# A change to a kernel

A Trainium2 kernel in Tile. Each change is traced through the code before it is run; then its result is given, and at the end why.

## The inputs

From the reference program:

~~~python
D_MODEL = 2048
BATCH = 1
SEQ = 256
DEPTH = 1
ATTN_WIDTH = D_MODEL // 2
ATTN_HEAD_DIM = 128
ATTN_HEADS = ATTN_WIDTH // ATTN_HEAD_DIM
DILATED_BRANCHES = ((128, 1), (512, 4), (2048, 16))
ROPE_THETA = 500000.0
ROPE_DIM = ATTN_HEAD_DIM // 4
HG_WIDTH = D_MODEL - ATTN_WIDTH
HG_EXPAND = 128
HG_HEADS = HG_WIDTH // HG_EXPAND
HG_CHUNK = 64
MIX_WIDTH = ATTN_WIDTH + HG_WIDTH
IN_COLS = 3 * ATTN_WIDTH + 4 * HG_WIDTH
D_FF = 4 * D_MODEL
N_MOD = 6
EPS = 1e-6
N_MIXERS = 3
SB_HEADS = 16
SB_HEAD_DIM = D_MODEL // SB_HEADS
SB_WIDTH = SB_HEADS * SB_HEAD_DIM
Q_BLOCK = 128
GM_CHUNK = 128
GM_GROUPS = 16
GM_WIDTH = D_MODEL
GM_GROUP_DIM = GM_WIDTH // GM_GROUPS
SSD_INNER = 2 * D_MODEL
SSD_HEAD_DIM = 64
SSD_HEADS = SSD_INNER // SSD_HEAD_DIM
SSD_GROUPS = 8
SSD_HPG = SSD_HEADS // SSD_GROUPS
SSD_STATE = 128
SSD_CONV = 4
SSD_CHUNK = 128
SSD_CONV_DIM = SSD_INNER + 2 * SSD_GROUPS * SSD_STATE
SSD_PROJ = SSD_INNER + SSD_CONV_DIM + SSD_HEADS
def setup_inputs(seed=0):
    out = dict(first_inputs(seed))
    for name, value in second_inputs(seed + 1).items():
        if name != "x":
            out[name + "_2"] = value
    return out
def setup_inputs(seed=0):
    import zlib
    import numpy as np
    out = dict(_drawn_inputs(seed))
    spreads = {}
    factors = {'norm1_w': 4.108,
     'q_norm_w': 8.0,
     'k_norm_w': 8.0,
     'attn_out_norm_w': 4.353,
     'hg_lb_logits': 6.899,
     'hg_norm_w': 6.569,
     'norm_mix_g_2': 4.396,
     'norm_mlp_g_2': 3.654,
     'sb_q_norm_g_2': 8.0,
     'sb_k_norm_g_2': 8.0}
    for name, (base, spread) in spreads.items():
        noise = np.random.default_rng([zlib.crc32(name.encode()), seed]).standard_normal(out[name].shape)
        drawn = base * np.exp(spread * noise) if base else spread * noise
        out[name] = __import__('jax').numpy.asarray(drawn.astype(out[name].dtype))
    for name, factor in factors.items():
        out[name] = (out[name] * factor).astype(out[name].dtype)
    return out
~~~

## The kernel

This version passes the check below.

~~~python
import math
from contextlib import ExitStack
import numpy as np
import concourse.bass as bass
import concourse.tile as tile
from concourse import mybir
from concourse._compat import with_exitstack
F32 = mybir.dt.float32
F32R = mybir.dt.float32r
I32 = mybir.dt.int32
U8 = mybir.dt.uint8
AF = mybir.ActivationFunctionType
ALU = mybir.AluOpType
AX = mybir.AxisListType
P = 128
T = 256
D = 2048
NK = D // P
DH = 128
EPS = 1e-6
NEG = -1.0e30
KC = 2
C_N1, C_N2, C_MIX, C_MLP, C_AO, C_LB = 0, 16, 32, 48, 64, 72
C_Q, C_K, C_HG, C_SQ, C_SK = 88, 89, 90, 91, 92
C_ALL = 93
PIECES = (25600.0, 134.0, 1.921875, 0.005126953125, 1.621246337890625e-05,
          4.190951585769653e-08, 8.822098607197404e-11, 9.325873406851315e-14)
TWO_PI = (6.28125, 0.0019350051879882812, 3.019813448190689e-07)
ROUND = 12582912.0
@with_exitstack
def kernel_body(ctx: ExitStack, tc: tile.TileContext, I: dict, out: bass.AP, dbg=None):
    nc = tc.nc
    V, S, G, TE = nc.vector, nc.scalar, nc.gpsimd, nc.tensor
    cp = ctx.enter_context(tc.tile_pool(name="cp", bufs=1))
    xp = ctx.enter_context(tc.tile_pool(name="xp", bufs=1))
    wp = ctx.enter_context(tc.tile_pool(name="wp", bufs=HL))
    tp = ctx.enter_context(tc.tile_pool(name="tp", bufs=WT))
    sp = ctx.enter_context(tc.tile_pool(name="sp", bufs=4))
    ap = ctx.enter_context(tc.tile_pool(name="ap", bufs=4))
    psA = ctx.enter_context(tc.tile_pool(name="psA", bufs=4, space=bass.MemoryType.PSUM))
    psB = ctx.enter_context(tc.tile_pool(name="psB", bufs=4, space=bass.MemoryType.PSUM))
    def big():
        return tp.tile([P, 1024], F32, tag="w", name="w")
    def bank():
        return psB.tile([P, 512], F32, tag="ps", name="ps")
    def small(n, dt=F32):
        return sp.tile([P, n], dt, tag=f"s{n}", name=f"s{n}")
    def const(name, shape, dt=F32, tag=None):
        t = cp.tile(shape, dt, tag=tag or "c_" + name, name="c_" + name)
        nc.sync.dma_start(out=t, in_=I["const_" + name])
        return t
    def tap(name, t):
        if dbg is not None and name in dbg:
            nc.sync.dma_start(out=dbg[name], in_=t)
    ident = cp.tile([P, P], F32, name="ident")
    crow = big()[0:NK, 0:P]
    nc.sync.dma_start(out=crow, in_=I["c"].rearrange("a (k p) -> (a k) p", p=P))
    nc.scalar.dma_start(out=ident, in_=I["const_ident"])
    ones = cp.tile([P, P], F32, name="ones")
    V.memset(ones, 1.0)
    def logexp(after=None):
        if after is None:
            S.preload_act_table_set("natural_log_exp_and_others")
        else:
            with tc.issue_after(after.ins):
                S.preload_act_table_set("natural_log_exp_and_others")
    logexp()
    csil = cp.tile([P, NK], F32, name="csil")
    ps = bank()
    TE.transpose(ps[:, :NK], crow, ident[:NK, :NK])
    ctmp = small(NK)
    S.activation(ctmp, ps[:, :NK], AF.Exp, scale=-1.0)
    V.tensor_scalar(ctmp, ctmp, 1.0, None, ALU.add)
    V.reciprocal(ctmp, ctmp)
    V.tensor_tensor(csil, ps[:, :NK], ctmp, ALU.mult)
    x = xp.tile([P, 2, D], F32, name="x")
    cols = cp.tile([P, C_ALL], F32, name="cols")
    bcols = cp.tile([P, 6 * NK], F32, name="bcols")
    def col(at, k):
        return cols[:, at + k : at + k + 1]
    def x_input():
        for t in range(2):
            nc.sync.dma_start(out=x[:, t, :], in_=I["x"][0, t * P : (t + 1) * P, :])
    rows = big()[:, 0 : 2 * P]
    def small_loads():
        yield nc.sync.dma_start(out=rows[0 : 6 * NK, P : 2 * P], in_=I["b_ada"].rearrange("a (k p) -> (a k) p", p=P))
        for at, n, src in (
            (C_N1, 16, I["norm1_w"]), (C_N2, 16, I["norm2_w"]), (C_MIX, 16, I["norm_mix_g_2"]),
            (C_MLP, 16, I["norm_mlp_g_2"]), (C_AO, 8, I["attn_out_norm_w"]),
            (C_LB, 16, I["hg_lb_logits"]), (C_Q, 1, I["q_norm_w"]), (C_K, 1, I["k_norm_w"]),
            (C_HG, 1, I["hg_norm_w"]), (C_SQ, 1, I["sb_q_norm_g_2"]), (C_SK, 1, I["sb_k_norm_g_2"]),
        ):
            yield nc.sync.dma_start(out=rows[at : at + n, 0:P], in_=src.rearrange("a (k p) -> (a k) p", p=P))
    def small_columns():
        ps = bank()
        TE.transpose(ps[:, :C_ALL], rows[:C_ALL, 0:P], ident[:C_ALL, :C_ALL])
        TE.transpose(ps[:, P : P + 6 * NK], rows[: 6 * NK, P : 2 * P], ident[: 6 * NK, : 6 * NK])
        V.tensor_copy(cols, ps[:, :C_ALL])
        V.tensor_copy(bcols, ps[:, P : P + 6 * NK])
    def ada_steps(sec, done, halves=(0, 1), bias=False):
        for h in halves:
            acc = ap.tile([P, 1024], F32, tag="ada", name="ada")
            c = sec * D + h * 1024
            if bias:
                G.memset(acc, 0.0)
                nc.scalar.dma_start(out=acc[0:1, :], in_=I["b_ada"][0:1, c : c + 1024])
            for k in range(NK):
                w = wp.tile([P, 1024], F32, tag="raw", name="raw", bufs=RAW)
                nc.sync.dma_start(out=w, in_=I["w_ada"][0, k * P : (k + 1) * P, c : c + 1024])
                if k or bias:
                    V.scalar_tensor_tensor(acc, w, csil[:, k : k + 1], acc, ALU.mult, ALU.add)
                else:
                    V.tensor_scalar(acc, w, csil[:, k : k + 1], None, ALU.mult)
                yield
            done(acc, h)
    def sum_cols(res, acc, sec, k0, n):
        pt = bank()
        for j in range(n):
            TE.matmul(pt[:, j : j + 1], acc[:, j * P : (j + 1) * P], ones[:, 0:1], start=True, stop=True)
        V.tensor_tensor(res[:, k0 : k0 + n], pt[:, 0:n], bcols[:, sec * NK + k0 : sec * NK + k0 + n], ALU.add)
    done2 = []
    def ada_cols(res, sec, half=None):
        def done(acc, h):
            sum_cols(res, acc, sec, 8 * h, 8)
            if half is not None:
                half.append(h)
        return done
    def ada_rows(acc, h):
        for p in range(2):
            c = slice(p * 512, (p + 1) * 512)
            ps = bank()
            TE.matmul(ps, ones, acc[:, c], start=True, stop=True)
            S.copy(acc[:, c], ps)
        gates.append(acc)
    def gate_cols(i, b):
        return gates[2 * i + b // 2][:, (b % 2) * 512 : (b % 2 + 1) * 512]
    gates = []
    mod_scale = cp.tile([P, NK], F32, name="mod_scale")
    mod_shift = cp.tile([P, NK], F32, name="mod_shift")
    mod_a = cp.tile([P, NK], F32, name="mod_a")
    def ada_gain(at, k0=0, k1=NK):
        V.scalar_tensor_tensor(mod_a[:, k0:k1], mod_scale[:, k0:k1], 1.0, cols[:, at + k0 : at + k1],
                               ALU.add, ALU.mult)
    def rsqrt(ss, n, scale):
        m = small(n)
        V.tensor_scalar(m, ss, scale, EPS, ALU.mult, ALU.add)
        y = small(n)
        S.activation(y, m, AF.Ln)
        S.activation(y, y, AF.Exp, scale=-0.5)
        u = small(n)
        V.tensor_tensor(u, y, y, ALU.mult)
        V.scalar_tensor_tensor(u, u, -0.5, m, ALU.mult, ALU.mult)
        V.scalar_tensor_tensor(y, u, 1.5, y, ALU.add, ALU.mult)
        return y
    ada_queue, side_queue = [], []
    rate = {"ada": 0.0, "side": 0.0}
    due = {"ada": 0.0, "side": 0.0}
    def step(queue):
        while queue:
            try:
                next(queue[0])
                return
            except StopIteration:
                queue.pop(0)
    def ada_tick():
        step(ada_queue)
    def tick():
        for name, queue in (("ada", ada_queue), ("side", side_queue)):
            due[name] += rate[name]
            while due[name] >= 1.0:
                due[name] -= 1.0
                step(queue)
    def drain(queue):
        while queue:
            step(queue)
    def chunk(w, r0, c0):
        raw = wp.tile([P, KC, 512], F32, tag="raw", name="raw", bufs=RAW)
        nc.sync.dma_start(
            out=raw, in_=w[r0 : r0 + KC * P, c0 : c0 + 512].rearrange("(j p) n -> p j n", p=P)
        )
        hi = wp.tile([P, KC, 512], F32R, tag="hi", name="hi")
        lo = wp.tile([P, KC, 512], F32R, tag="lo", name="lo")
        with tc.high_priority(offset=AHEAD):
            S.copy(hi, raw)
            V.tensor_tensor(lo, raw, hi.bitcast(F32), ALU.subtract)
        return hi, lo
    def banks2():
        return [psA.tile([P, 512], F32, tag="acc", name="acc") for _ in range(2)]
    def gemm(xh, xl, w, r0, c0, accs, kr=(0, NK), first=True, last=True):
        for k0 in range(kr[0], kr[1], KC):
            hi, lo = chunk(w, r0 + k0 * P, c0)
            for t in range(2):
                for j in range(KC):
                    k = k0 + j
                    a, b = xh[:, k, t * P : (t + 1) * P], xl[:, k, t * P : (t + 1) * P]
                    TE.matmul(accs[t], a, hi[:, j, :], start=first and k == kr[0], stop=False, skip_group_check=True)
                    TE.matmul(accs[t], a, lo[:, j, :], start=False, stop=False, skip_group_check=True)
                    TE.matmul(accs[t], b, hi[:, j, :], start=False, stop=last and k == kr[1] - 1, skip_group_check=True)
            tick()
    def gemm_t(xh, xl, w, r0, c0, accs, kr=(0, NK), first=True, last=True):
        for k0 in range(kr[0], kr[1], KC):
            hi, lo = chunk(w, r0 + k0 * P, c0)
            for m in range(4):
                o = accs[m // 2][:, (m % 2) * T : (m % 2 + 1) * T]
                for j in range(KC):
                    k = k0 + j
                    a, b = hi[:, j, m * P : (m + 1) * P], lo[:, j, m * P : (m + 1) * P]
                    TE.matmul(o, a, xh[:, k, :], start=first and k == kr[0] and m % 2 == 0, stop=False, skip_group_check=True)
                    TE.matmul(o, a, xl[:, k, :], start=False, stop=False, skip_group_check=True)
                    TE.matmul(o, b, xh[:, k, :], start=False, stop=last and k == kr[1] - 1, skip_group_check=True)
            tick()
    def transposes(dst, src):
        TE.transpose(dst, src, ident)
    def split_cols(ps, yh, yl, k, g):
        for j in range(2):
            p = ps[:, j * T : (j + 1) * T]
            S.activation(yh[:, k + j, :], p, AF.Copy, scale=col(g, k + j))
            V.scalar_tensor_tensor(
                yl[:, k + j, :], p, col(g, k + j), yh[:, k + j, :].bitcast(F32), ALU.mult, ALU.subtract
            )
    def block_transposed(b, src=None):
        if src is None:
            src = [x[:, t, b * 512 : (b + 1) * 512] for t in range(2)]
        for h in range(2):
            ps = bank()
            for j in range(2):
                k = 2 * h + j
                for t in range(2):
                    transposes(ps[:, j * T + t * P : j * T + (t + 1) * P], src[t][:, k * P : (k + 1) * P])
            yield 4 * b + 2 * h, ps
    def block_sumsq(b, ss):
        for t in range(2):
            j = big()
            S.activation(
                j[:, 0:512], x[:, t, b * 512 : (b + 1) * 512], AF.Square,
                accum_out=ss[:, t * 4 + b : t * 4 + b + 1],
            )
    def row_rsqrt(ss):
        s2 = small(2)
        V.tensor_reduce(s2, ss.rearrange("p (t b) -> p t b", t=2), AX.X, ALU.add)
        return rsqrt(s2, 2, 1.0 / D)
    def block_raw(b, src=None):
        t = big()
        for k, ps in block_transposed(b, src):
            S.copy(t[:, (k % 4) * T : (k % 4 + 2) * T], ps)
        return t
    def norm_full(ss):
        r = row_rsqrt(ss)
        d = big()[:, 0:T]
        ps = bank()
        for t in range(2):
            V.tensor_scalar(d[:, t * P : (t + 1) * P], ident, r[:, t : t + 1], None, ALU.mult)
            TE.matmul(ps[:, t * P : (t + 1) * P], ones, d[:, t * P : (t + 1) * P], start=True, stop=True)
        rb = cp.tile([P, T], F32, tag="rb", name="rb")
        S.copy(rb, ps[:, 0:T])
        return rb
    def norm_apply(raws, rb, yh, yl, ks=range(NK)):
        for k in ks:
            y = raws[k // 4][:, (k % 4) * T : (k % 4 + 1) * T]
            V.scalar_tensor_tensor(y, y, mod_a[:, k : k + 1], rb, ALU.mult, ALU.mult)
            S.activation(yh[:, k, :], y, AF.Identity, bias=mod_shift[:, k : k + 1])
            V.scalar_tensor_tensor(
                yl[:, k, :], y, mod_shift[:, k : k + 1], yh[:, k, :].bitcast(F32), ALU.add, ALU.subtract
            )
    def pair(name):
        return [xp.tile([P, NK, T], F32R, tag=f"{name}{i}", name=f"{name}{i}") for i in range(2)]
    def head_norm(accs, r=None):
        ss = small(8)
        for t in range(2):
            for h in range(4):
                S.activation(sp.tile([P, P], F32, tag="junk", name="junk", bufs=2), accs[t][:, h * DH : (h + 1) * DH], AF.Square,
                             scale=1.0 if r is None else r[:, t : t + 1], accum_out=ss[:, t * 4 + h : t * 4 + h + 1])
        rr = rsqrt(ss, 8, 1.0 / DH)
        if r is not None:
            V.tensor_tensor(rr.rearrange("p (t h) -> p t h", t=2), rr.rearrange("p (t h) -> p t h", t=2),
                            r.unsqueeze(2).to_broadcast([P, 2, 4]), ALU.mult)
        y = big()
        for t in range(2):
            for h in range(4):
                S.activation(y[:, t * 512 + h * DH : t * 512 + (h + 1) * DH], accs[t][:, h * DH : (h + 1) * DH],
                             AF.Copy, scale=rr[:, t * 4 + h : t * 4 + h + 1])
        return y
    def heads_transposed(y, g):
        r = big()
        for h in range(2):
            ps = bank()
            for j in range(2):
                for t in range(2):
                    k = 2 * h + j
                    transposes(ps[:, j * T + t * P : j * T + (t + 1) * P],
                               y[:, t * 512 + k * P : t * 512 + (k + 1) * P])
            S.activation(r[:, h * 512 : (h + 1) * 512], ps, AF.Copy, scale=g)
        return r
    def scores(qT, kT, h):
        ps = bank()
        q, k = qT[:, h * T : (h + 1) * T], kT[:, h * T : (h + 1) * T]
        TE.matmul(ps[:, 0:P], q[:, 0:P], k[:, 0:P], start=True, stop=True)
        TE.matmul(ps[:, P : 3 * P], q[:, P:T], k, start=True, stop=True)
        return ps
    def probs_transposed(p):
        ps = bank()
        for i in range(3):
            transposes(ps[:, i * P : (i + 1) * P], p[:, i * P : (i + 1) * P])
        return ps
    xT = pair("xT")
    raws = []
    def first_norm():
        ss = small(8)
        for b in range(4):
            block_sumsq(b, ss)
        r = row_rsqrt(ss)
        for b in range(4):
            y = big()
            for t in range(2):
                S.activation(y[:, t * 512 : (t + 1) * 512], x[:, t, b * 512 : (b + 1) * 512], AF.Copy,
                             scale=r[:, t : t + 1])
            raws.append(block_raw(b, [y[:, t * 512 : (t + 1) * 512] for t in range(2)]))
    ready = []
    def first_scale(k0, k1):
        for k in range(k0, k1):
            y = raws[k // 4][:, (k % 4) * T : (k % 4 + 1) * T]
            S.activation(y, y, AF.Copy, scale=mod_a[:, k : k + 1])
    def first_apply(k0, k1):
        for k in range(k0, k1):
            y = raws[k // 4][:, (k % 4) * T : (k % 4 + 1) * T]
            S.activation(xT[0][:, k, :], y, AF.Identity, bias=mod_shift[:, k : k + 1])
            V.scalar_tensor_tensor(
                xT[1][:, k, :], y, mod_shift[:, k : k + 1], xT[0][:, k, :].bitcast(F32), ALU.add, ALU.subtract
            )
    def ada_first():
        for g, (k0, k1) in enumerate(GROUPS):
            n = (k1 - k0) * P
            kk = 1024 // n
            acc = big()
            for i, (sec, res) in enumerate(((1, mod_scale), (0, mod_shift))):
                a = acc[:, i * 512 : i * 512 + n]
                c = sec * D + k0 * P
                for k in range(0, NK, kk):
                    if (k // kk) % 2:
                        w = wp.tile([P, kk, n], F32, tag="raw", name="raw", bufs=RAW)
                    else:
                        w = ap.tile([P, kk, n], F32, tag="ada", name="ada")
                    nc.sync.dma_start(
                        out=w,
                        in_=I["w_ada"][0, k * P : (k + kk) * P, c : c + n].rearrange("(j p) n -> p j n", p=P),
                    )
                    for j in range(kk):
                        cc = csil[:, k + j : k + j + 1]
                        if k + j == 0:
                            V.tensor_scalar(a, w[:, j, :], cc, None, ALU.mult)
                        else:
                            V.scalar_tensor_tensor(a, w[:, j, :], cc, a, ALU.mult, ALU.add)
                    yield
                with tc.high_priority(offset=COLS):
                    sum_cols(res, a, sec, k0, k1 - k0)
                    if i == 0:
                        ada_gain(C_N1, k0, k1)
                        first_scale(k0, k1)
                    else:
                        first_apply(k0, k1)
            ready.append(g)
    ada_queue.append(ada_first())
    ada_queue.append(ada_steps(2, ada_rows, bias=True))
    for h in range(2):
        ada_queue.append(ada_steps(4, ada_cols(mod_scale, 4), [h]))
        ada_queue.append(ada_steps(3, ada_cols(mod_shift, 3, done2), [h]))
    for _ in range(XAT):
        ada_tick()
    x_input()
    first_norm()
    for i, _ in enumerate(small_loads()):
        if i % 2 and i < 2 * (SMALL - XAT):
            ada_tick()
    small_columns()
    w_in = I["w_in"][0]
    AQ, AK, AV, GQ, GF, GI, GG = (1024 * i for i in range(7))
    early = [(gemm_t, GF), (gemm_t, GQ), (gemm, GI), (gemm_t, GF + 512), (gemm_t, GQ + 512), (gemm, GI + 512),
             (gemm, AQ), (gemm, AK)]
    held = [xp.tile([P, 8, 512], F32, tag=f"yT{i}", name=f"held{i}") for i in range(2)]
    kept = {}
    for i, (_, c0) in enumerate(early):
        kept[c0] = [held[i // 4][:, (i % 4) * 2 + j, :] for j in range(2)]
    def seed(accs, kept):
        for a, o in zip(accs, kept):
            S.copy(a, o)
    rate["ada"] = EARLY
    for g, kr in enumerate(GROUPS[:-1]):
        while len(ready) <= g:
            ada_tick()
        for f, c0 in early:
            accs = banks2()
            if g:
                seed(accs, kept[c0])
            f(*xT, w_in, 0, c0, accs, kr=kr, first=g == 0)
            for o, a in zip(kept[c0], accs):
                S.copy(o, a)
    while len(ready) < len(GROUPS):
        ada_tick()
    posi = small(2, I32)
    for t in range(2):
        nc.sync.dma_start(out=posi[:, t : t + 1], in_=I["positions"][0, t * P : (t + 1) * P].unsqueeze(1))
    posf = sp.tile([P, 2], F32, tag="posf", name="posf", bufs=1)
    V.tensor_copy(posf, posi)
    invf = const("invf", [P, 16])
    cs = cp.tile([P, 2, 16], F32, name="cs")
    sn = cp.tile([P, 2, 16], F32, name="sn")
    ang, m, n, tmp, na = (sp.tile([P, 32], F32, tag="rope", name="rope", bufs=5) for _ in range(5))
    def rnd(o, a, scale):
        V.tensor_scalar(o, a, scale, ROUND, ALU.mult, ALU.add)
        V.tensor_scalar(o, o, -ROUND, None, ALU.add)
    def minus(o, a, c):
        V.tensor_scalar(tmp, a, c, None, ALU.mult)
        V.tensor_tensor(o, o, tmp, ALU.subtract)
    for t in range(2):
        V.tensor_scalar(ang[:, t * 16 : (t + 1) * 16], invf, posf[:, t : t + 1], None, ALU.mult)
    rnd(m, ang, 1.0 / (2 * math.pi * 4096))
    for c in PIECES[0:3]:
        minus(ang, m, c)
    rnd(na, ang, 1.0 / (2 * math.pi))
    minus(ang, na, TWO_PI[0])
    for c in PIECES[3:5]:
        minus(ang, m, c)
        rnd(n, ang, 1.0 / (2 * math.pi))
        minus(ang, n, TWO_PI[0])
        V.tensor_tensor(na, na, n, ALU.add)
    for c in TWO_PI[1:]:
        minus(ang, na, c)
    for c in PIECES[5:]:
        minus(ang, m, c)
    rnd(n, ang, 1.0 / (2 * math.pi))
    for c in TWO_PI:
        minus(ang, n, c)
    V.tensor_scalar(ang, ang, math.pi * (1 - 1e-7), -math.pi * (1 - 1e-7), ALU.min, ALU.max)
    S.activation(sn.rearrange("p t f -> p (t f)"), ang, AF.Sin)
    logexp(S.activation(tmp, ang, AF.Sin, scale=0.5))
    V.tensor_tensor(tmp, tmp, tmp, ALU.mult)
    V.tensor_scalar(cs.rearrange("p t f -> p (t f)"), tmp, -2.0, 1.0, ALU.mult, ALU.add)
    def rotation(name, at, scale):
        w = cp.tile([P, 32], F32, name="bc_" + name)
        nc.sync.dma_start(out=w, in_=I[name][:, 0:32].to_broadcast([P, 32]))
        rot = cp.tile([P, 4, 2, 16], F32, name="rot_" + name)
        for i, (z, o) in enumerate(((cs, 0), (sn, 16), (cs, 16), (sn, 0))):
            V.tensor_tensor(rot[:, i], z, w[:, o : o + 16].unsqueeze(1).to_broadcast([P, 2, 16]), ALU.mult)
        c = cp.tile([P, 1], F32, name="col_" + name)
        V.tensor_copy(c, col(at, 0))
        V.memset(c[0:32, :], 1.0)
        V.tensor_scalar(c, c, scale, None, ALU.mult)
        return rot, c
    qrot, qcol = rotation("q_norm_w", C_Q, DH ** -0.5)
    krot, kcol = rotation("k_norm_w", C_K, 1.0)
    dil_add = const("dil_add", [P, 3 * P], tag="add")
    lvl = cp.tile([P, 8, P], U8, name="lvl")
    lvi = tp.tile([P, 8, P], I32, tag="w", name="w")
    nc.sync.dma_start(out=lvi, in_=I["const_lvl"])
    V.tensor_copy(lvl, lvi)
    lb = cp.tile([P, 8], F32, name="lb")
    omlb = cp.tile([P, 8], F32, name="omlb")
    l0, l1 = cols[:, C_LB : C_LB + 8], cols[:, C_LB + 8 : C_LB + 16]
    mx, e0, e1 = small(8), small(8), small(8)
    V.tensor_tensor(mx, l0, l1, ALU.max)
    V.tensor_tensor(e0, l0, mx, ALU.subtract)
    V.tensor_tensor(e1, l1, mx, ALU.subtract)
    S.activation(e0, e0, AF.Exp)
    S.activation(e1, e1, AF.Exp)
    V.tensor_tensor(e1, e0, e1, ALU.add)
    V.reciprocal(e1, e1)
    V.tensor_tensor(lb, e0, e1, ALU.mult)
    V.tensor_scalar(omlb, lb, -1.0, 1.0, ALU.mult, ALU.add)
    def project(f, c0):
        accs = banks2()
        if c0 not in kept:
            f(*xT, w_in, 0, c0, accs)
            return accs
        seed(accs, kept[c0])
        f(*xT, w_in, 0, c0, accs, kr=GROUPS[-1], first=False)
        return accs
    def win(c0):
        return project(gemm, c0)
    def win_t(c0):
        return project(gemm_t, c0)
    def values(accs, r=None, scale=1.0):
        v = big()
        for t in range(2):
            if r is None:
                S.activation(v[:, t * 512 : (t + 1) * 512], accs[t], AF.Copy, scale=scale)
            else:
                S.activation(v[:, t * 512 : (t + 1) * 512], accs[t], AF.Copy, scale=r[:, t : t + 1])
        return v
    def act_of(accs, func):
        e = big()
        for i in range(2):
            ins = S.activation(e[:, i * 512 : (i + 1) * 512], accs[i], func)
        logexp(ins)
        return e
    def gates_of(g):
        f = act_of(win_t(GF + 512 * g), AF.Sigmoid)
        for h in range(4):
            c = f[:, h * T : (h + 1) * T]
            S.activation(c, c, AF.Identity, scale=omlb[:, 4 * g + h : 4 * g + h + 1],
                         bias=lb[:, 4 * g + h : 4 * g + h + 1])
        return f
    def hgrn(f, q, v, res):
        K = big()
        S.activation(K, f, AF.Identity, scale=-1.0, bias=1.0)
        Q = big()
        V.tensor_tensor(Q, q, f, ALU.mult)
        aT = big()
        G.memset(aT, 0.0)
        a3 = aT.rearrange("p (a b) -> p a b", a=8)
        yield
        def level(i, qq):
            n = P if i == 7 else P // 2
            for half in range(2):
                ps = bank()
                for j in range(4):
                    c = slice((half * 4 + j) * P, (half * 4 + j + 1) * P)
                    o = ps[:, j * n : (j + 1) * n]
                    m = qq[:, c]
                    if i < 7:
                        m = m.rearrange("p (n two h) -> p n two h", two=2, h=1 << i)[:, :, 1, :]
                        o = o.rearrange("p (n h) -> p n h", h=1 << i)
                    TE.matmul(o, K[:, c], m, start=True, stop=True)
                d3 = a3[:, half * 4 : half * 4 + 4, :]
                if i in (5, 6):
                    hh = 1 << i
                    p4 = ps[:, 0 : 4 * n].rearrange("p (a n h) -> p a n h", a=4, h=hh)
                    for u in range(0, P, 2 * hh):
                        S.copy(d3[u : u + hh, :, u + hh : u + 2 * hh], p4[u : u + hh, :, u // (2 * hh), :])
                elif i == 7:
                    V.copy_predicated(d3, lvl[:, i : i + 1, :].to_broadcast([P, 4, P]),
                                      ps.rearrange("p (a b) -> p a b", a=4))
                else:
                    hh = 1 << i
                    p4 = ps[:, 0 : 4 * n].rearrange("p (a n h) -> p a n h", a=4, h=hh)
                    mk = lvl[:, i, :].rearrange("p (n two h) -> p n two h", two=2, h=hh)[:, :, 1, :]
                    d5 = d3.rearrange("p a (n two h) -> p a n two h", two=2, h=hh)[:, :, :, 1, :]
                    V.copy_predicated(d5, mk.unsqueeze(1).to_broadcast([P, 4, n // hh, hh]), p4)
        level(7, q)
        yield
        gt = big()
        gate, at = f, 0
        for i in range(7):
            hh = 1 << i
            n = 1024 // (2 * hh)
            level(i, Q)
            yield
            k4 = K.rearrange("p (n two h) -> p n two h", two=2, h=hh)
            q4 = Q.rearrange("p (n two h) -> p n two h", two=2, h=hh)
            g3 = gate.rearrange("p (n two) -> p n two", two=2)
            V.tensor_tensor(k4[:, :, 0, :], k4[:, :, 0, :], g3[:, :, 1:2].to_broadcast([P, n, hh]), ALU.mult)
            V.tensor_tensor(q4[:, :, 1, :], q4[:, :, 1, :], g3[:, :, 0:1].to_broadcast([P, n, hh]), ALU.mult)
            if i < 6:
                up = gt[:, at : at + n]
                V.tensor_tensor(up, g3[:, :, 0], g3[:, :, 1], ALU.mult)
                gate, at = up, at + n
            yield
        psc = bank()
        for h in range(4):
            TE.matmul(psc[:, h * P : (h + 1) * P], K[:, h * T : h * T + P], Q[:, h * T + P : (h + 1) * T],
                      start=True, stop=True)
        aC = big()[:, 0:512]
        S.copy(aC, psc)
        yield
        os = [bank(), bank()]
        for h in range(4):
            d = slice(h * DH, (h + 1) * DH)
            TE.matmul(os[0][:, d], aT[:, 2 * h * P : (2 * h + 1) * P], v[:, d], start=True, stop=True)
            TE.matmul(os[1][:, d], aC[:, d], v[:, d], start=True, stop=False)
            TE.matmul(os[1][:, d], aT[:, (2 * h + 1) * P : (2 * h + 2) * P], v[:, 512 + h * DH : 512 + (h + 1) * DH],
                      start=False, stop=True)
        res.append(head_norm(os))
        yield
    def hgrn_out(e, ho, g):
        o = ho[g]
        V.tensor_tensor(o, o, e, ALU.mult)
        yield
        for h in range(2):
            ps = bank()
            for j in range(2):
                for t in range(2):
                    k = 2 * h + j
                    transposes(ps[:, j * T + t * P : j * T + (t + 1) * P],
                               o[:, t * 512 + k * P : t * 512 + (k + 1) * P])
            k = 8 + 4 * g + 2 * h
            pv = ps.rearrange("p (a b) -> p a b", a=2)
            S.activation(mT[0][:, k : k + 2, :], pv, AF.Copy, scale=col(C_HG, 0))
            V.scalar_tensor_tensor(mT[1][:, k : k + 2, :], pv, col(C_HG, 0), mT[0][:, k : k + 2, :].bitcast(F32),
                                   ALU.mult, ALU.subtract)
            yield
    def rope(y, rot):
        v = y.rearrange("p (t h d) -> p t h d", t=2, h=4)
        a, b = v[:, :, :, 0:16], v[:, :, :, 16:32]
        ca, sb, cb, sa = (rot[:, i].unsqueeze(2).to_broadcast([P, 2, 4, 16]) for i in range(4))
        t = big()
        t1, t2, t3, t4 = (t[:, i * 128 : (i + 1) * 128].rearrange("p (t h d) -> p t h d", t=2, h=4) for i in range(4))
        V.tensor_tensor(t1, a, ca, ALU.mult)
        V.tensor_tensor(t2, b, sb, ALU.mult)
        V.tensor_tensor(t3, b, cb, ALU.mult)
        V.tensor_tensor(t4, a, sa, ALU.mult)
        V.tensor_tensor(a, t1, t2, ALU.subtract)
        V.tensor_tensor(b, t3, t4, ALU.add)
    def rotated(y, rot, c):
        rope(y, rot)
        yield
        return heads_transposed(y, c)
    def attention(g, yq, yk, v, at):
        qT = yield from rotated(yq, qrot, qcol)
        yield
        kT = yield from rotated(yk, krot, kcol)
        yield
        for pr in range(2):
            s = big()[:, 0:768]
            for j in range(2):
                ps = scores(qT, kT, 2 * pr + j)
                V.tensor_tensor(s[:, j * 384 : (j + 1) * 384], ps[:, 0:384], dil_add, ALU.add)
            s3 = s.rearrange("p (h s) -> p h s", h=2)
            yield
            nm = small(4)
            V.tensor_reduce(nm[:, 0:2], s3[:, :, 0:P], AX.X, ALU.max, negate=True)
            V.tensor_reduce(nm[:, 2:4], s3[:, :, P : 3 * P], AX.X, ALU.max, negate=True)
            l = small(4)
            for j in range(2):
                S.activation(s3[:, j, 0:P], s3[:, j, 0:P], AF.Exp, bias=nm[:, j : j + 1],
                             accum_out=l[:, j : j + 1])
                S.activation(s3[:, j, P : 3 * P], s3[:, j, P : 3 * P], AF.Exp, bias=nm[:, 2 + j : 3 + j],
                             accum_out=l[:, 2 + j : 3 + j])
            rl = small(4)
            V.reciprocal(rl, l)
            yield
            po = bank()
            pT = big()
            for j in range(2):
                h = 2 * pr + j
                ps = probs_transposed(s3[:, j, :])
                p = pT[:, j * 384 : (j + 1) * 384]
                S.copy(p, ps[:, 0:384])
                v0, v1 = v[:, h * DH : (h + 1) * DH], v[:, 512 + h * DH : 512 + (h + 1) * DH]
                TE.matmul(po[:, j * P : (j + 1) * P], p[:, 0:P], v0, start=True, stop=True)
                TE.matmul(po[:, T + j * P : T + (j + 1) * P], p[:, P : 2 * P], v0, start=True, stop=False)
                TE.matmul(po[:, T + j * P : T + (j + 1) * P], p[:, 2 * P : 3 * P], v1, start=False, stop=True)
            for t in range(2):
                for j in range(2):
                    c = g * 512 + (2 * pr + j) * DH
                    S.activation(at[t][:, c : c + DH], po[:, t * T + j * P : t * T + (j + 1) * P], AF.Copy,
                                 scale=rl[:, 2 * t + j : 2 * t + j + 1])
            yield
    def attention_out(at):
        ssa = small(2)
        for t in range(2):
            j = big()
            S.activation(j, at[t], AF.Square, accum_out=ssa[:, t : t + 1])
        r = rsqrt(ssa, 2, 1.0 / 1024)
        for t in range(2):
            V.tensor_scalar(at[t], at[t], r[:, t : t + 1], None, ALU.mult)
        yield
        for h in range(4):
            ps = bank()
            for j in range(2):
                for t in range(2):
                    k = 2 * h + j
                    transposes(ps[:, j * T + t * P : j * T + (t + 1) * P], at[t][:, k * P : (k + 1) * P])
            split_cols(ps, mT[0], mT[1], 2 * h, C_AO)
            yield
    ho = []
    rate["ada"], rate["side"] = ADA, SIDE
    f = gates_of(0)
    q = act_of(win_t(GQ), AF.Silu)
    v = values(win(GI), scale=DH ** -0.5)
    side_queue.append(hgrn(f, q, v, ho))
    v = values(win(AV))
    at = [big(), big()]
    side_queue.append(attention(0, head_norm(win(AQ)), head_norm(win(AK)), v, at))
    yq = head_norm(win(AQ + 512))
    f = gates_of(1)
    q = act_of(win_t(GQ + 512), AF.Silu)
    v = values(win(GI + 512), scale=DH ** -0.5)
    side_queue.append(hgrn(f, q, v, ho))
    yk = head_norm(win(AK + 512))
    mT = pair("yT")
    v = values(win(AV + 512))
    side_queue.append(attention(1, yq, yk, v, at))
    side_queue.append(attention_out(at))
    for g in range(2):
        e = act_of(win(GG + 512 * g), AF.Silu)
        side_queue.append(hgrn_out(e, ho, g))
    drain(side_queue)
    tap("mh", mT[0].bitcast(F32))
    ss = small(8)
    raws = []
    for b in range(4):
        accs = banks2()
        gemm(*mT, I["w_out"][0], 0, b * 512, accs)
        with tc.high_priority(offset=CHAIN[0]):
            gate = gate_cols(0, b)
            c = slice(b * 512, (b + 1) * 512)
            tm = big()
            for t in range(2):
                V.tensor_tensor(tm[:, t * 512 : (t + 1) * 512], accs[t], gate, ALU.mult)
                V.tensor_tensor(x[:, t, c], x[:, t, c], tm[:, t * 512 : (t + 1) * 512], ALU.add)
            block_sumsq(b, ss)
            raws.append(block_raw(b))
    tap("x1", x)
    xT = pair("xT")
    with tc.high_priority(offset=CHAIN[1]):
        rb = norm_full(ss)
    def second_apply(h):
        while len(done2) <= h:
            ada_tick()
        with tc.high_priority(offset=CHAIN[2]):
            ada_gain(C_N2, 8 * h, 8 * h + 8)
            norm_apply(raws, rb, *xT, ks=range(8 * h, 8 * h + 8))
    second_apply(0)
    def ffn(xT, w1, w2, done, halfway=None):
        facc = None
        for c in range(4):
            hT = pair("yT")
            pend = []
            if c == 0 and halfway is not None:
                for b in range(2):
                    pend.append(banks2())
                    gemm_t(*xT, w1, 0, b * 512, pend[b], kr=(0, 8), last=False)
                halfway()
            for b in range(4):
                if b < len(pend):
                    accs = pend[b]
                    gemm_t(*xT, w1, 0, b * 512, accs, kr=(8, 16), first=False)
                else:
                    accs = banks2()
                    gemm_t(*xT, w1, 0, c * D + b * 512, accs)
                for i in range(2):
                    k = b * 4 + i * 2
                    r = big()[:, 0:512].rearrange("p (a b) -> p a b", a=2)
                    S.activation(r, accs[i].rearrange("p (a b) -> p a b", a=2), AF.Relu)
                    V.tensor_tensor(r, r, r, ALU.mult)
                    S.copy(hT[0][:, k : k + 2, :], r)
                    V.tensor_tensor(hT[1][:, k : k + 2, :], r, hT[0][:, k : k + 2, :].bitcast(F32), ALU.subtract)
            if facc is None:
                facc = [big() for _ in range(4)]
            for b in range(4):
                accs = banks2()
                gemm(*hT, w2, c * D, b * 512, accs)
                for t in range(2):
                    f = facc[b][:, t * 512 : (t + 1) * 512]
                    if c == 0:
                        S.copy(f, accs[t])
                    else:
                        V.tensor_tensor(f, f, accs[t], ALU.add)
                if c == 3:
                    done(b, facc[b])
    ada_queue.append(ada_steps(5, ada_rows, bias=True))
    xT2 = []
    ss2 = small(8)
    def next_block(b, g):
        block_sumsq(b, ss2)
        for k, ps in block_transposed(b):
            split_cols(ps, xT2[0], xT2[1], k, g)
    def done1(b, f):
        if b == 0:
            xT2.extend(pair("xT"))
        c = slice(b * 512, (b + 1) * 512)
        for t in range(2):
            ft = f[:, t * 512 : (t + 1) * 512]
            V.tensor_tensor(ft, ft, gate_cols(1, b), ALU.mult)
            V.tensor_tensor(x[:, t, c], x[:, t, c], ft, ALU.add)
        next_block(b, C_MIX)
    def halfway():
        second_apply(1)
        rate["ada"] = 0.25
    rate["ada"] = LATE
    ffn(xT, I["w_ff1"][0], I["w_ff2"][0], done1, halfway)
    tap("x2", x)
    r1 = sp.tile([P, 2], F32, tag="r1", name="r1", bufs=1)
    V.tensor_copy(r1, row_rsqrt(ss2))
    sqcol = cp.tile([P, 1], F32, name="sqcol")
    V.tensor_scalar(sqcol, col(C_SQ, 0), DH ** -0.5, None, ALU.mult)
    sb_add = const("sb_add", [P, 3 * P], tag="add")
    wqkv = I["sb_w_qkv_2"][0]
    xT = list(xT2)
    oT = pair("yT")
    def sproj(c0):
        accs = banks2()
        gemm(*xT, wqkv, 0, c0, accs)
        return accs
    def stick(g):
        qT = heads_transposed(head_norm(sproj(512 * g), r1), sqcol)
        kT = heads_transposed(head_norm(sproj(D + 512 * g), r1), col(C_SK, 0))
        v = values(sproj(2 * D + 512 * g), r1)
        for pr in range(2):
            z = big()[:, 0:768]
            for j in range(2):
                ps = scores(qT, kT, 2 * pr + j)
                V.tensor_tensor(z[:, j * 384 : (j + 1) * 384], ps[:, 0:384], sb_add, ALU.add)
            e = big()[:, 0:768]
            S.activation(e, z, AF.Abs)
            S.activation(e, e, AF.Exp, scale=-1.0)
            S.activation(e, e, AF.Ln, bias=1.0)
            nl = big()[:, 0:768]
            V.scalar_tensor_tensor(nl, z, 0.0, e, ALU.max, ALU.add)
            V.scalar_tensor_tensor(z, z, 0.0, e, ALU.min, ALU.subtract)
            sc = big()[:, 0:772].rearrange("p (h s) -> p h s", h=2)
            z3 = z.rearrange("p (h s) -> p h s", h=2)
            n3 = nl.rearrange("p (h s) -> p h s", h=2)
            V.memset(sc[:, :, P : P + 1], 0.0)
            V.memset(sc[:, :, 385:386], 0.0)
            for j in range(2):
                for a, o, ln in ((0, 0, P), (P, P + 1, T)):
                    V.tensor_tensor_scan(
                        sc[:, j, o : o + ln][:, ::-1], ones[:, 0:1].to_broadcast([P, ln]),
                        n3[:, j, a : a + ln][:, ::-1], 0.0, ALU.mult, ALU.add,
                    )
            V.tensor_tensor(z3[:, :, 0:P], z3[:, :, 0:P], sc[:, :, 1 : P + 1], ALU.subtract)
            V.tensor_tensor(z3[:, :, P : 3 * P], z3[:, :, P : 3 * P], sc[:, :, P + 2 : 386], ALU.subtract)
            S.activation(z, z, AF.Exp)
            aT = big()
            po = bank()
            for j in range(2):
                h = 2 * pr + j
                ps = probs_transposed(z3[:, j, :])
                a = aT[:, j * 384 : (j + 1) * 384]
                S.copy(a, ps[:, 0:384])
                v0, v1 = v[:, h * DH : (h + 1) * DH], v[:, 512 + h * DH : 512 + (h + 1) * DH]
                TE.matmul(po[:, j * T : (j + 1) * T], v0, a[:, 0:T], start=True, stop=False)
                TE.matmul(po[:, j * T + P : (j + 1) * T], v1, a[:, T : 3 * P], start=False, stop=True)
            k = 4 * g + 2 * pr
            pv = po.rearrange("p (a b) -> p a b", a=2)
            S.copy(oT[0][:, k : k + 2, :], pv)
            V.tensor_tensor(oT[1][:, k : k + 2, :], pv, oT[0][:, k : k + 2, :].bitcast(F32), ALU.subtract)
    for g in range(4):
        stick(g)
    tap("oh", oT[0].bitcast(F32))
    ss2 = small(8)
    xT2 = pair("xT")
    wo = I["sb_w_o_2"][0]
    pend = {}
    for b in range(4):
        if b == 0:
            for bb in range(2):
                pend[bb] = banks2()
                gemm(*oT, wo, 0, bb * 512, pend[bb], kr=(0, 12), last=False)
        if b in pend:
            accs = pend.pop(b)
            gemm(*oT, wo, 0, b * 512, accs, kr=(12, 16), first=False)
        else:
            accs = banks2()
            gemm(*oT, wo, 0, b * 512, accs)
        c = slice(b * 512, (b + 1) * 512)
        for t in range(2):
            V.tensor_tensor(x[:, t, c], x[:, t, c], accs[t], ALU.add)
        next_block(b, C_MLP)
    tap("x3", x)
    r2 = sp.tile([P, 2], F32, tag="r2", name="r2", bufs=1)
    r = row_rsqrt(ss2)
    V.tensor_tensor(r2, r, r, ALU.mult)
    def done2(b, f):
        c = slice(b * 512, (b + 1) * 512)
        for t in range(2):
            V.scalar_tensor_tensor(x[:, t, c], f[:, t * 512 : (t + 1) * 512], r2[:, t : t + 1], x[:, t, c],
                                   ALU.mult, ALU.add)
            nc.sync.dma_start(out=out[0, t * P : (t + 1) * P, c], in_=x[:, t, c])
    ffn(xT2, I["mlp_w_in_2"][0], I["mlp_w_out_2"][0], done2)
SIDE = 1.25
AHEAD = 400
CHAIN = (400, 400, 400)
COLS = 200
EARLY = 1.0
XAT = 4
SMALL = 7
GROUPS = [(0, 4), (4, 8), (8, 12), (12, 16)]
RAW = 7
HL = 4
WT = 10
ADA = 0.86
LATE = 1.5
def constants():
    t = np.arange(P)
    tt = np.concatenate([np.repeat(t[:, None], P, 1), np.repeat(t[:, None] + P, 2 * P, 1)], 1)
    ss = np.concatenate([np.arange(P), np.arange(2 * P)])[None, :]
    d = tt - ss
    mul = ((d >= 0) & (d <= 128)) * 1 + ((d >= 0) & (d % 4 == 0)) * 1 + ((d >= 0) & (d % 16 == 0)) * 1
    lvl = np.zeros((P, 8, P), np.int32)
    s, q = t[:, None], t[None, :]
    for i, h in enumerate((1, 2, 4, 8, 16, 32, 64)):
        lvl[:, i, :] = (s // (2 * h) == q // (2 * h)) & (s % (2 * h) < h) & (q % (2 * h) >= h)
    lvl[:, 7, :] = s == q
    inv = np.array([1.0, 0.44036659598350525, 0.1939227432012558, 0.08539710193872452, 0.03760603070259094,
                    0.016560440883040428, 0.007292664609849453, 0.0032114461064338684, 0.0014142135623842478,
                    0.0006227724370546639, 0.00027424818836152554, 0.00012076973507646471,
                    5.3182957344688475e-05, 2.34199997066753e-05, 1.0313385246263351e-05, 4.541670477919979e-06],
                   np.float32)
    return {
        "ident": np.eye(P, dtype=np.float32),
        "invf": np.ascontiguousarray(np.broadcast_to(inv, (P, 16))),
        "dil_add": np.where(mul > 0, np.log(np.maximum(mul, 1)), NEG).astype(np.float32),
        "lvl": lvl,
        "sb_add": np.where(d > 0, 0.0, NEG).astype(np.float32),
    }
_INS = ["x", "c", "positions", "norm1_w", "w_ada", "b_ada", "w_in", "q_norm_w", "k_norm_w", "attn_out_norm_w",
        "hg_lb_logits", "hg_norm_w", "w_out", "norm2_w", "w_ff1", "w_ff2", "norm_mix_g_2", "norm_mlp_g_2",
        "sb_w_qkv_2", "sb_q_norm_g_2", "sb_k_norm_g_2", "sb_w_o_2", "mlp_w_in_2", "mlp_w_out_2"]
def kernel(**inputs):
    import concourse.bacc as _bacc
    from concourse.bass_utils import run_bass_kernel_spmd as _run
    nc = _bacc.Bacc("TRN2", target_bir_lowering=False, num_devices=1)
    arrays, args = {}, {}
    data = {n: np.ascontiguousarray(inputs[n]) for n in _INS}
    data.update({"const_" + n: a for n, a in constants().items()})
    for name, a in data.items():
        arrays[f"in_{name}_dram"] = a
        args[name] = nc.dram_tensor(
            f"in_{name}_dram", a.shape, mybir.dt.from_np(a.dtype), kind="ExternalInput"
        ).ap()
    o = nc.dram_tensor("out_0_dram", (1, T, D), F32, kind="ExternalOutput").ap()
    with tile.TileContext(nc) as tc:
        kernel_body(tc, args, o)
    r = _run(nc, [arrays], core_ids=[0])
    return r.results[0]["out_0_dram"]
~~~

## The check

Each version is built for the chip and then run in the instruction-level simulator with its race detector on. The run must end, and the outputs must be finite and agree with the reference within bounds. A version can fail by a data race, a semaphore race, a deadlock, NaN or inf, wrong values, a read of memory that it has not written, or a refusal by the build. The simulator fills memory that was never written with NaN and refuses most reads of bytes that still belong to an earlier tile. Tile gives a tile its slot at its first write; tiles of one tag take their slots in the order in which the code first writes them, while other ready work may be reordered; a deadlock over slots is found when the kernel is built.

## Change 1, to the kernel above

~~~diff
--- before.py
+++ after.py
@@ -374,12 +374,19 @@
     small_columns()
     w_in = I["w_in"][0]
     AQ, AK, AV, GQ, GF, GI, GG = (1024 * i for i in range(7))
-    early = [(gemm_t, GF), (gemm_t, GQ), (gemm, GI), (gemm_t, GF + 512), (gemm_t, GQ + 512), (gemm, GI + 512),
-             (gemm, AQ), (gemm, AK)]
+    order = [(gemm_t, GF), (gemm_t, GQ), (gemm, GI), (gemm, AV), (gemm, AQ), (gemm, AK), (gemm, AQ + 512),
+             (gemm_t, GF + 512), (gemm_t, GQ + 512), (gemm, GI + 512), (gemm, AK + 512), (gemm, AV + 512),
+             (gemm, GG), (gemm, GG + 512)]
+    early = order[:BLOCKS]
     held = [xp.tile([P, 8, 512], F32, tag=f"yT{i}", name=f"held{i}") for i in range(2)]
     kept = {}
     for i, (_, c0) in enumerate(early):
-        kept[c0] = [held[i // 4][:, (i % 4) * 2 + j, :] for j in range(2)]
+        j = i - (BLOCKS - 8)
+        if j < 0:
+            t = big()
+            kept[c0] = [t[:, h * 512 : (h + 1) * 512] for h in range(2)]
+        else:
+            kept[c0] = [held[j // 4][:, (j % 4) * 2 + h, :] for h in range(2)]
     def seed(accs, kept):
         for a, o in zip(accs, kept):
             S.copy(a, o)
@@ -389,11 +396,14 @@
             ada_tick()
         for f, c0 in early:
             accs = banks2()
-            if g:
+            if g in SEED:
                 seed(accs, kept[c0])
-            f(*xT, w_in, 0, c0, accs, kr=kr, first=g == 0)
+            f(*xT, w_in, 0, c0, accs, kr=kr, first=g not in SEED)
             for o, a in zip(kept[c0], accs):
-                S.copy(o, a)
+                if g == 0 or g in SEED:
+                    S.copy(o, a)
+                else:
+                    V.tensor_tensor(o, o, a, ALU.add)
     while len(ready) < len(GROUPS):
         ada_tick()
     posi = small(2, I32)
@@ -865,6 +875,8 @@
 EARLY = 1.0
 XAT = 4
 SMALL = 7
+BLOCKS = 8
+SEED = (1, 2)
 GROUPS = [(0, 4), (4, 8), (8, 12), (12, 16)]
 RAW = 7
 HL = 4
~~~

### Trace

**Step 1. The diff in order.**
- Hunk 1: `early` becomes `order[:BLOCKS]`, a new selection of column blocks. `kept[c0]` maps to `held` slices (tags `yT0`, `yT1`) or, where `j < 0`, to `big()` tiles (tag `w`).
- Hunk 2: conditions on `g` become `g in SEED`. A `V.tensor_tensor(o, o, a, ALU.add)` branch appears; it would read psA banks.
- Hunk 3: `BLOCKS = 8`, `SEED = (1, 2)` at module level.

**Step 2. Which blocks, and where they live.** `order[:8]` is GF, GQ, GI, AV, AQ, AK, AQ+512, GF+512. The old list had GQ+512 and GI+512 in place of AV and AQ+512. With `j = i - (8 - 8) = i`, `j` runs 0 to 7 and `j < 0` never holds, so no `big()` is taken here. First: `held[0][:, 0..1, :]`; i=3: `held[0][:, 6..7, :]`; last: `held[1][:, 6..7, :]`. All 16 slices are distinct and in bounds.

**Step 3. The g tests.** `GROUPS[:-1]` gives g = 0, 1, 2. g=0: no seed, `first=True`, copy out. g=1 and g=2: seed, `first=False`, copy out. The add branch never runs. This is the former arithmetic, block by block.

**Step 4. Does a seed land under set written-bits?** The Trainium skill's PSUM page says ScalarE writes do not alter the bits, and that a matmul without `first_mm` adds only where they are set. Group 0 leaves bits set over the whole of each bank it uses: `gemm` starts with one 512-column write; in `gemm_t`, m=0 starts and sets columns 0 to 255, while m=1 without start sets 256 to 511. Later seeded matmuls clear nothing, and an unseeded projection again finishes with every column set. Only `banks2` uses psA, always in full. The new mixture of block kinds therefore keeps the seeds valid.

**Step 5. Do the consumers match?** `project` reads `kept[c0]`, seeds, and runs `kr=GROUPS[-1]` with `first=False`. AV and AQ+512 are early under `gemm` and consumed by `win`; GF+512 is early under `gemm_t` and consumed by `win_t`. Layouts agree. GQ+512 and GI+512 are now absent from `kept` and take the full 16-k path with a start. No block loses or repeats a contraction group.

**Step 6. Reuse of yT0/yT1.** The last `held` read is the GF+512 seed. `mT` is first written in `attention_out`, queued only after AV+512. Every held read precedes it.

**Step 7. Can the changed tick pattern overfill tag `w` (10 slots)?** Kept blocks now cost 2 ticks and others 8, so side generators advance at different places. After n ticks, floor(1.25n) side steps have been offered; those meeting an empty queue are lost. At `ho = []` no `w` tile remains live: `raws`, `rows` and `lvi` have had their last reads.

Lifetimes in `hgrn`: step 1 writes K, Q, aT; q dies after step 2; gt is written at step 4, where f dies; gt dies at step 16; step 17 reads K and Q last and writes aC; step 18 writes the output and ends v, aT, aC.

- n=1–6: f0, q0, v0: 3 live.
- AV, n=7–8: three steps. q0 is gone; f0, v0, K, Q, aT plus the AV values: 6.
- AQ, n=9–10: steps 4–5. Step 4 peaks at 7, then f0 leaves; the normed AQ tile makes 7.
- AK, n=11–12: steps 6–8; its tile makes 8.
- AQ+512, n=13–14: steps 9–10; its tile makes 9.
- GF+512, n=15–16: steps 11–13; f1 makes exactly 10: v0, K, Q, aT, gt, vAV, yq0, yk0, yq1, f1.

**Step 8. The next trips from ten live.** GQ+512 has ticks 17–24. Steps 14–16 write no new `w` tile, and step 16 ends gt: 9. Step 17 writes aC: at most 10, then K and Q are gone: 8. Step 18 leaves ho0, vAV, yq0, yk0, yq1, f1: 6. The exhausted generator is popped and attention 0 begins in the same step at tick 21. By tick 24 five attention steps have run: qT and kT replace yq0 and yk0, and `s` makes 7. q1 makes 8.

GI+512, n=25–32: attention step 6 adds none; step 7 writes pT, 9. s and pT have their final reads before the two `at` tiles are written, leaving 9 afterwards. Step 8 writes the second `s`: 10. qT and kT have their last reads there, so pT at step 10 makes 9. That step leaves ho0, yq1, f1, q1, at0, at1: 6. The queue then runs empty, and v1 makes 7.

**Step 9. The second hgrn.** AK+512, n=33–40, gives ten steps. Step 1 adds K, Q, aT to seven: 10. q1 goes: 9. gt at step 4 makes 10, then f1 goes: 9. yk1 makes 10. AV+512, n=41–48: step 16 frees gt, step 17 peaks at 10, step 18 leaves ho0, ho1, yq1, yk1, at0, at1: 6. AV values make 7. Attention 1 peaks at 9, since its `at` tiles are already live. During GG ticks no more accumulate, and `attention_out` starts from five, `hgrn_out` from fewer. Ten is reached several times and eleven never; code order is thus a workable slot order.

**Step 10. Other pools.** psB tiles are consumed within one side step or one `done`, never across a yield. Tag `s4` is used only by attention, one generator at a time: nm, l, rl fit four slots. `head_norm` takes ss, m, y, u of `s8` within one call: four slots.

**Step 11. Ada progress.** The early loop has 8 blocks × 2 ticks per group, as before. The mixer has 8×2 + 6×8 = 64 ticks, also the former total, so `gates` holds its entries before `gate_cols(0, b)`. The `ada` tag's order does not move.

**Step 12. Forecast.** Operands are of kinds already legal: ScalarE fp32 between PSUM and SBUF, with dependencies tracked by Tile. The riskiest point is `w` occupancy when f1, the second attention `s`, or the second K/Q/aT arrives; the counts close it at 10 of `WT = 10`. The newly kept AV and AQ+512 are closed by `seed(accs, kept[c0])` in `project`. A pass is expected, with slot deadlock as the remaining doubt.

Verdict before the run: it passes the check (chance of passing: 88 in 100).

### Result

The version passed the check.

## Why change 1 passed

A near version deadlocked:

~~~text
DeadlockException: Deadlock detected!
Tile c_sb_add_11912 (needed by I-11913, InstDMACopy from kernel.py::50) is waiting for a slot of tag 'add' of pool 'cp' (bufs=1); all of that tag's slots are held by c_dil_add_2236.
Tile w_3546 (needed by I-3582, InstTensorTensor from kernel.py::561) is waiting for a slot of tag 'w' (without tag= or offset=, a tile's tag is its name) of pool 'tp' (bufs=10); all of that tag's slots are held by w_2540, w_2541, w_2824, w_2929, w_3121, w_3130, w_3455, w_3486, w_3488, w_3490.
[cut]
~~~

From that version to this one:

~~~diff
--- before.py
+++ after.py
@@ -397,9 +397,12 @@
         for f, c0 in early:
             accs = banks2()
-            if g:
+            if g in SEED:
                 seed(accs, kept[c0])
-            f(*xT, w_in, 0, c0, accs, kr=kr, first=g == 0)
+            f(*xT, w_in, 0, c0, accs, kr=kr, first=g not in SEED)
             for o, a in zip(kept[c0], accs):
-                S.copy(o, a)
+                if g == 0 or g in SEED:
+                    S.copy(o, a)
+                else:
+                    V.tensor_tensor(o, o, a, ALU.add)
     while len(ready) < len(GROUPS):
         ada_tick()
@@ -873,5 +876,6 @@
 XAT = 4
 SMALL = 7
-BLOCKS = 10
+BLOCKS = 8
+SEED = (1, 2)
 GROUPS = [(0, 4), (4, 8), (8, 12), (12, 16)]
 RAW = 7
~~~

The tightest place is the second `hgrn`. `up = gt[:, at : at + n]` is written by an instruction that reads `f`, so `f` keeps its slot of tag `w` until `gt` has one.

With `BLOCKS = 8`, GQ+512 and GI+512 run all 16 k and give 8 ticks each. Attention 0 ends inside them, so K, Q, aT and `gt` arrive during AK+512. At `gt` the live tiles are ho0, yq1, f1, v1, at0, at1, K, Q, aT and `gt`: exactly `WT = 10`. `f1` then leaves before `yk` is written.

With `BLOCKS = 10` those two blocks give 2 ticks each. By recount, attention 0 then takes all ten side steps of AK+512, and `yk` is written before the second `hgrn` starts. Ten tiles are held when `gt` asks. The message fits: `w_2540`, `w_2541` are likely `at`, `w_3486`, `w_3488`, `w_3490` likely K, Q, aT, and `w_3546` is `gt`: line 561, counted in the near version, is the `V.tensor_tensor(up, ...)` that first writes it. The `add` wait is likely downstream: `c_dil_add_2236` is still needed by attention.

The deciding rule, from the code and message: tag `w` has ten slots, and a tile read by the write that needs the slot cannot be released. The `SEED` hunk is inert, since `g in (1, 2)` equals `if g` for g = 0, 1, 2.

On a chip. No chip run of this version is shown, and a pass in the simulator leaves that open.

The trace in hindsight. The forecast was right. Steps 7 to 9 decided it: the occupancy of tag `w`, recounted with ticks at 1.25 side steps each, reaches ten and never eleven in code order. Step 9 named the deciding moment, `gt` at ten followed by the release of f1, before yk1.



The result settles the remaining doubt in step 12, a slot deadlock, for this version in the checker. Steps 3 and 5, on the unused add branch and the matching layouts, also hold against the code. No step rested on left-out lines.

To carry over. When a change moves work out of blocks whose loops drive side generators through `tick()`, recount the live tiles of the shared tag at each new tile, and check whether the instruction that first writes a tile also reads the one whose release it needs.
